# A change to a kernel

A Trainium2 kernel in Tile. Each change is traced through the code before it is run; then its result is given, and at the end why.

## The inputs

From the reference program:

~~~python
D_MODEL = 1024
BATCH = 1
SEQ = 512
DEPTH = 1
DEC_BATCH = 8
DEC_SEQ = 1
PAST_LEN = 4096
PAGE_SIZE = 128
POOL_WINDOWS = (2, 4, 8, 16)
N_POOL_GROUPS = len(POOL_WINDOWS)
POOL_GROUP_DIM = D_MODEL // 8
POOL_DIM = N_POOL_GROUPS * POOL_GROUP_DIM
POOL_STATE = max(POOL_WINDOWS) - 1
SSD_HEAD_DIM = 64
SSD_HEADS = D_MODEL // SSD_HEAD_DIM
SSD_DIM = SSD_HEADS * SSD_HEAD_DIM
SSD_GROUPS = 2
SSD_STATE = 128
SSD_CONV = 4
SSD_CHUNK = 128
CONV_DIM = SSD_DIM + 2 * SSD_GROUPS * SSD_STATE
MIX_DIM = POOL_DIM + SSD_DIM
IN_DIM = POOL_DIM + SSD_DIM + CONV_DIM + SSD_HEADS
FFN_DIM = 2816
EPS = 1e-6
kernel_name = "hymba_pool_ssd_macaron_step"
_drawn_inputs = setup_inputs
def setup_inputs(seed: int = 0) -> dict:
    key = jax.random.key(seed)
    ks = jax.random.split(key, 24)
    f32 = jnp.float32
    nrm = lambda k, shape, s: jax.random.normal(k, shape, f32) * s
    gain = lambda k, shape: 1.0 + 0.05 * jax.random.normal(k, shape, f32)
    dt0 = jnp.exp(jax.random.uniform(ks[13], (DEPTH, SSD_HEADS), f32,
                                     np.log(1e-3).astype(np.float32), np.log(1e-1).astype(np.float32)))
    return {
        "x_prompt": nrm(ks[0], (BATCH, SEQ, D_MODEL), 1.0),
        "x_sample": nrm(ks[1], (DEC_BATCH, DEC_SEQ, D_MODEL), 1.0),
        "state_pool": nrm(ks[2], (DEPTH, DEC_BATCH, POOL_STATE, POOL_DIM), 1.0),
        "state_conv": nrm(ks[3], (DEPTH, DEC_BATCH, SSD_CONV - 1, CONV_DIM), 1.0),
        "state_ssm": nrm(ks[4], (DEPTH, DEC_BATCH, SSD_HEADS, SSD_HEAD_DIM, SSD_STATE), 0.1),
        "ffn1_norm": gain(ks[5], (DEPTH, D_MODEL)),
        "ffn1_w_gate": nrm(ks[6], (DEPTH, D_MODEL, FFN_DIM), D_MODEL ** -0.5),
        "ffn1_w_up": nrm(ks[7], (DEPTH, D_MODEL, FFN_DIM), D_MODEL ** -0.5),
        "ffn1_w_down": nrm(ks[8], (DEPTH, FFN_DIM, D_MODEL), FFN_DIM ** -0.5),
        "mix_norm": gain(ks[9], (DEPTH, D_MODEL)),
        "w_in": nrm(ks[10], (DEPTH, D_MODEL, IN_DIM), D_MODEL ** -0.5),
        "w_pool": nrm(ks[11], (DEPTH, N_POOL_GROUPS, POOL_GROUP_DIM, POOL_GROUP_DIM), POOL_GROUP_DIM ** -0.5),
        "pool_scale": gain(ks[12], (DEPTH, POOL_DIM)),
        "conv_w": nrm(ks[14], (DEPTH, SSD_CONV, CONV_DIM), SSD_CONV ** -0.5),
        "conv_b": nrm(ks[15], (DEPTH, CONV_DIM), 0.01),
        "dt_bias": dt0 + jnp.log(-jnp.expm1(-dt0)),
        "a_log": jnp.log(jax.random.uniform(ks[16], (DEPTH, SSD_HEADS), f32, 1.0, 16.0)),
        "d_skip": gain(ks[17], (DEPTH, SSD_HEADS)),
        "ssd_norm": gain(ks[18], (DEPTH, SSD_DIM)),
        "w_out": nrm(ks[19], (DEPTH, MIX_DIM, D_MODEL), MIX_DIM ** -0.5),
        "ffn2_norm": gain(ks[20], (DEPTH, D_MODEL)),
        "ffn2_w_gate": nrm(ks[21], (DEPTH, D_MODEL, FFN_DIM), D_MODEL ** -0.5),
        "ffn2_w_up": nrm(ks[22], (DEPTH, D_MODEL, FFN_DIM), D_MODEL ** -0.5),
        "ffn2_w_down": nrm(ks[23], (DEPTH, FFN_DIM, D_MODEL), FFN_DIM ** -0.5),
        "final_norm": gain(jax.random.fold_in(key, 99), (D_MODEL,)),
    }
def setup_inputs(seed=0):
    import zlib
    import numpy as np
    out = dict(_drawn_inputs(seed))
    spreads = {}
    factors = {'pool_scale': 3.169, 'conv_b': 3.067, 'd_skip': 2.942, 'ffn2_norm': 3.977}
    for name, (base, spread) in spreads.items():
        noise = np.random.default_rng([zlib.crc32(name.encode()), seed]).standard_normal(out[name].shape)
        drawn = base * np.exp(spread * noise) if base else spread * noise
        out[name] = __import__('jax').numpy.asarray(drawn.astype(out[name].dtype))
    for name, factor in factors.items():
        out[name] = (out[name] * factor).astype(out[name].dtype)
    return out
~~~

## The kernel

This version passes the check below. Parts that the changes do not touch are left out, as marked.

~~~python
from contextlib import ExitStack
import numpy as np
import concourse.bass as bass
import concourse.tile as tile
from concourse import mybir
from concourse._compat import with_exitstack
F32 = mybir.dt.float32
F32R = mybir.dt.float32r
AF = mybir.ActivationFunctionType
ALU = mybir.AluOpType
PSUM = bass.MemoryType.PSUM
DRAM = bass.MemoryType.DRAM
P = 128
D = 1024
SEQ = 512
NS = 8
NT = SEQ + NS
HB = NT // 2
HALVES = (slice(0, HB), slice(HB, NT))
KD = D // P
FFN = 2816
KF = FFN // P
EPS = 1e-6
NH = 16
CH = 128
NC = SEQ // CH
WINDOWS = (2, 4, 8, 16)
PAST = 15
NX = 8
CHUNKS = (8, 8, 6)
NG = 9
ON_ACT = 4
CONV_PLAN = (
    "b0 b1 d0 b2 b3 x0 x1 v0 d1 x2 x3 d2 X0 p0 y0 c0 A0 p1 x4 m0 x5 B0 c1 p2 m1 A1 x6 c2 p3 A2 B1 x7 "
    "c3 X1 m2 A3 B2 e0"
)
GATE_PLAN = (
    "s2 A4 z0 B3 z1 s2 m3 z2 s2 B4 z3 s2 A5 G0 z4 B5 A6 z5 s2 s2 z6 s2 A7 z7 B6 s2 o0 H0 o1 B7 G1 o2 "
    "o3 g0 g1 H1 g2 g3"
)
LAST_PLAN = "h0 h2 h1 n0 h3 n1 n2 n3"
SAMPLE_U = 3 + SEQ
LU = SAMPLE_U + 4 * NS
SAMPLE_P = PAST + SEQ
LP = SAMPLE_P + 16 * NS
VEC = {}
_o = 0
for _n, _w in (("ffn1_norm", KD), ("mix_norm", KD), ("ffn2_norm", KD), ("final_norm", KD), ("pool_scale", 4),
               ("conv_w", 48), ("conv_b", 12), ("ssd_norm", NX), ("d_skip", NX), ("a_log", NX)):
    VEC[_n] = _o
    _o += _w
NVEC = _o
@with_exitstack
def tile_trunk_step(ctx: ExitStack, tc: tile.TileContext, ins: dict, outs: dict):
    nc = tc.nc
    def pool(name, side, **kw):
        return tc.alloc_tile_pool(name=name, bufs=1, side=side, reuse_waits="tile", **kw)
    cst = ctx.enter_context(tc.tile_pool(name="cst", bufs=1, side="left"))
    act = ctx.enter_context(tc.tile_pool(name="act", bufs=1, side="left"))
    wp = ctx.enter_context(tc.tile_pool(name="wp", bufs=3, side="right"))
    tmp = ctx.enter_context(tc.tile_pool(name="tmp", bufs=3, side="right"))
    dr = ctx.enter_context(tc.tile_pool(name="dr", bufs=1, space=DRAM))
    ps = [None]
    def bank(name):
        return ps[0].tile([P, 512], F32, tag="ps", name=name)
    vx = act.tile([P, NVEC + KD * NT], F32, tag="h", name="h")
    vec = vx[:, :NVEC]
    h = vx[:, NVEC:].rearrange("p (d t) -> p d t", d=KD)
    def v(name, i, n=P):
        return vec[:n, VEC[name] + i : VEC[name] + i + 1]
    ones = cst.tile([P, P], F32, tag="ones", name="ones")
    nc.vector.memset(ones, 1.0)
    eps = cst.tile([P, 1], F32, tag="eps", name="eps")
    nc.vector.memset(eps, EPS)
    def raw_pair(name):
        return wp.tile([P, 2, 1024], F32, tag="raw", bufs=2, name=f"raw_{name}")
    half = []
    def raw_tile(name):
        if not half:
            t = raw_pair(name)
            half.extend([t[:, 1], t[:, 0]])
        return half.pop()
    def split(src, n, name, hp, nb, tags):
        hi, lo = (hp.tile([P, 1024], F32R, tag=t, bufs=nb, name=f"{t}_{name}")[:, :n] for t in tags)
        h, l = hi, lo
        if len(src.shape) == 3:
            h, l = (t.rearrange("p (j c) -> p j c", j=src.shape[1]) for t in (hi, lo))
        nc.scalar.copy(h, src)
        nc.vector.tensor_tensor(out=l, in0=src, in1=h.bitcast(F32), op=ALU.subtract)
        return hi, lo
    def load_unit(src, n, name):
        raw = raw_tile(name)[:, :n]
        nc.sync.dma_start(out=raw, in_=src)
        return split(raw, n, name, wp, 3, ("whi", "wlo"))
    def mm3(ps, whi, wlo, xhi, xlo, start, stop, **kw):
        nc.tensor.matmul(ps, whi, xhi, start=start, stop=False, **kw)
        nc.tensor.matmul(ps, whi, xlo, start=False, stop=False, **kw)
        nc.tensor.matmul(ps, wlo, xhi, start=False, stop=stop, **kw)
    def ws(w, k, m=P):
        return w[:, k * m : (k + 1) * m]
    def stat(name):
        return (act.tile([P, NT], F32, tag="acc", name=f"acc_{name}"),
                act.tile([P, NT], F32, tag="r", name=f"r_{name}"))
    def new_x(xp, name):
        xh = xp.tile([P, KD, NT], F32R, tag="xa", bufs=2, name=f"xh_{name}")
        xl = xp.tile([P, KD, NT], F32R, tag="xa", bufs=2, name=f"xl_{name}")
        return xh, xl, *stat(name)
    def prep(nx, norm, d, hs, name):
        xh, xl, acc, _ = nx
        g = v(norm, d)
        nc.scalar.activation(out=xh[:, d, hs], in_=h[:, d, hs], func=AF.Copy, scale=g)
        nc.vector.scalar_tensor_tensor(out=xl[:, d, hs], in0=h[:, d, hs], scalar=g, in1=xh[:, d, hs].bitcast(F32),
                                       op0=ALU.mult, op1=ALU.subtract)
        sumsq(acc, d, hs, name)
    def sumsq(acc, d, hs, name):
        n = hs.stop - hs.start
        if d == 0:
            nc.scalar.activation(out=acc[:, hs], in_=h[:, d, hs], func=AF.Square)
        else:
            sq = tmp.tile([P, HB], F32, tag="ta", name=f"sq_{name}_{d}")
            nc.scalar.activation(out=sq[:, :n], in_=h[:, d, hs], func=AF.Square)
            nc.vector.tensor_tensor(out=acc[:, hs], in0=acc[:, hs], in1=sq[:, :n], op=ALU.add)
    def squares(nx, wx, d, name):
        if d == 0:
            nc.scalar.activation(out=nx[2], in_=h[:, d], func=AF.Square)
            return
        sq = wx.tile([P, 2, HB], F32, tag="tg", bufs=2, name=f"sq_{name}_{d}").rearrange("p b t -> p (b t)")
        nc.scalar.activation(out=sq, in_=h[:, d], func=AF.Square)
        nc.vector.tensor_tensor(out=nx[2], in0=nx[2], in1=sq, op=ALU.add)
    def rstd(r, acc, hs, width, name):
        ps = bank(f"psr_{name}")[:, : hs.stop - hs.start]
        for k, sq in enumerate(acc):
            nc.tensor.matmul(ps, ones, sq, start=k == 0, stop=k == len(acc) - 1)
        nc.scalar.activation(out=r[:, hs], in_=ps, func=AF.Sqrt, bias=eps, scale=1.0 / width)
        nc.vector.reciprocal(out=r[:, hs], in_=r[:, hs])
    def rstds(nx, name):
        for b, hs in enumerate(HALVES):
            rstd(nx[3], [nx[2][:, hs]], hs, D, f"{name}{b}")
    def new_xt(xp, name):
        return (xp.tile([P, KD // 2, 7, HB], F32R, tag="xth", name=f"xth_{name}"),
                xp.tile([P, KD // 2, 7, HB], F32R, tag="xtl", name=f"xtl_{name}"), *stat(name))
    def scaled(gp, nb, norm, j, name):
        xg = gp.tile([P, 4, HB], F32, tag="g", bufs=nb, name=f"xg_{name}{j}")
        for d, out in ((j, xg[:, 0::3]), (j + KD // 2, xg[:, 1:3])):
            nc.scalar.activation(out=out, in_=h[:, d].rearrange("p (b t) -> p b t", b=2), func=AF.Copy,
                                 scale=v(norm, d))
        return xg
    def prep_pair(nx, gp, nb, xg, j, name):
        xth, xtl, _, _ = nx
        xd = gp.tile([P, 4, HB], F32, tag="g", bufs=nb, name=f"xd_{name}{j}")
        nc.vector.tensor_tensor(out=xd[:, 0:2], in0=xg[:, 0::2], in1=xg[:, 3:4].to_broadcast([P, 2, HB]),
                                op=ALU.subtract)
        nc.vector.scalar_tensor_tensor(out=xd[:, 2], in0=xd[:, 1], scalar=-1.0, in1=xg[:, 0], op0=ALU.mult,
                                       op1=ALU.subtract)
        nc.vector.scalar_tensor_tensor(out=xd[:, 3], in0=xd[:, 2], scalar=-1.0, in1=xg[:, 1], op0=ALU.mult,
                                       op1=ALU.subtract)
        for s, t in ((xg[:, 0:3], slice(0, 3)), (xd, slice(3, 7))):
            nc.scalar.copy(xth[:, j, t], s)
            nc.vector.tensor_tensor(out=xtl[:, j, t], in0=s, in1=xth[:, j, t].bitcast(F32), op=ALU.subtract)
    class Ffn:
        def __init__(self, nx, i, wx, gp, direct):
            self.nx, self.i, self.wx, self.gp, self.direct = nx, i, wx, gp, direct
            self.w, self.A, self.BE, self.ac, self.g, self.tg, self.raw, self.banks = ({} for _ in range(8))
        def plain_load(self, f, j=None):
            if f not in self.raw:
                self.raw[f] = raw_pair(f"{self.i}_{f}")
            src = ins[f"w{self.i}gu"]
            for u in range(2):
                if j is None:
                    nc.sync.dma_start(out=self.raw[f][:, u], in_=src[2 * f + u])
                    continue
                q = (t.rearrange("p (q c) -> p q c", q=2)[:, :, j * P : j * P + P]
                     for t in (self.raw[f][:, u], src[2 * f + u]))
                nc.sync.dma_start(out=next(q), in_=next(q))
        def plain(self, f, xg, j, us=(0, 1)):
            for u in us:
                if (f, u) not in self.banks:
                    n = f"P{self.i}_{f}{u}"
                    if f == 1 and u == 0:
                        bs = [ps[0].tile([P, 512], F32, tag="A", bufs=2, name=f"{n}{b}") for b in range(2)]
                    else:
                        t = ps[0].tile([P, 2, 512], F32, tag="BE", bufs=2, name=n)
                        bs = [t[:, 0], t[:, 1]]
                    self.banks[f, u] = bs
                for q in range(2):
                    for b, slot in enumerate(((0, 1), (3, 2))):
                        nc.tensor.matmul(self.banks[f, u][b][:, :HB], ws(self.raw[f][:, u], j + 4 * q), xg[:, slot[q]],
                                         start=j == q == 0, stop=j == 3 and q == 1, skip_group_check=True)
        def plain_out(self, f):
            tg = self.wx.tile([P, 2, HB], F32, tag="tg", bufs=2, name=f"tg{self.i}_{f}")
            g = self.g[f] = self.gp.tile([P, 2, 2, HB], F32R, tag="g", bufs=NG, name=f"g{self.i}_{f}")
            for b, hs in enumerate(HALVES):
                nc.vector.tensor_tensor(out=tg[:, b], in0=self.banks[f, 0][b][:, :HB], in1=self.nx[3][:, hs], op=ALU.mult)
            nc.scalar.activation(out=tg, in_=tg, func=AF.Silu)
            for b in range(2):
                nc.vector.scalar_tensor_tensor(out=tg[:, b], in0=self.banks[f, 1][b][:, :HB], scalar=-1.0, in1=tg[:, b],
                                               op0=ALU.mult, op1=ALU.mult)
            nc.scalar.copy(g[:, 0], tg)
            nc.vector.tensor_tensor(out=g[:, 1], in0=tg, in1=g[:, 0].bitcast(F32), op=ALU.subtract)
        def load(self, f):
# ... lines 201 to 206 left out
            s1 = wx.tile([P, 2, 512], F32, tag="sw", bufs=2, name=f"s1_{n}")
            s2 = wx.tile([P, 2, 512], F32, tag="sw", bufs=2, name=f"s2_{n}")
            up0 = raw[:, 1, :512].unsqueeze(1).to_broadcast([P, 2, 512])
            diag = bass.AP(up0.tensor, up0.offset - 1024, [up0.ap[0], (1536, 2), up0.ap[2]])
            nc.vector.tensor_tensor(out=s1, in0=diag, in1=up0, op=ALU.add)
            nc.vector.tensor_tensor(out=s2[:, 0], in0=s1[:, 1], in1=raw[:, 0, :512], op=ALU.add)
# ... lines 213 to 217 left out
        def product(self, f, p):
            js = range(KD // 2)
            if f not in self.A:
                self.load(f)
                n = f"{self.i}_{f}"
                self.A[f] = ps[0].tile([P, 512], F32, tag="A", bufs=2, name=f"A{n}")
                self.BE[f] = ps[0].tile([P, 2, 512], F32, tag="BE", bufs=2, name=f"BE{n}")
                self.ac[f] = [self.wx.tile([P, 2, HB], F32, tag="ac", bufs=3, name=f"ac{n}_{q}") for q in range(2)]
            slot, dst, opens = {1: (0, 0, True), 2: (1, 1, True), 5: (3, 2, True), 6: (5, 0, False),
                                3: (2, 2, False), 7: (4, 0, False), 4: (6, 0, False)}[p]
            out = self.A[f] if dst == 0 else self.BE[f][:, dst - 1]
            (whi, wlo), k0 = self.w[f][p]
            xth, xtl = self.nx[:2]
            for j in js:
                mm3(out[:, :HB], ws(whi, k0 + j), ws(wlo, k0 + j), xth[:, j, slot], xtl[:, j, slot], opens and j == 0,
                    j == KD // 2 - 1, skip_group_check=True)
            a, c = self.ac[f]
            keep = {1: a[:, 0], 6: a[:, 1], 7: c[:, 0], 5: c[:, 1]}.get(p)
            if keep is not None:
                nc.scalar.copy(keep, out[:, :HB])
            if p == 7:
                nc.vector.tensor_tensor(out=c[:, 0], in0=c[:, 0], in1=c[:, 1], op=ALU.add)
        def gates(self, f):
            tg = self.tg[f] = self.wx.tile([P, 2, HB], F32, tag="tg", bufs=2, name=f"tg{self.i}_{f}")
            nc.vector.tensor_tensor(out=tg, in0=self.BE[f][:, :, :HB], in1=self.ac[f][0], op=ALU.add)
            nc.vector.tensor_tensor(out=tg, in0=tg, in1=self.nx[3].rearrange("p (b t) -> p b t", b=2), op=ALU.mult)
            nc.scalar.activation(out=tg, in_=tg, func=AF.Silu)
            nc.vector.tensor_tensor(out=tg[:, 1], in0=self.ac[f][1][:, 0], in1=tg[:, 1], op=ALU.mult)
        def close(self, f):
            tg = self.tg[f]
            nc.vector.tensor_tensor(out=tg[:, 0], in0=self.A[f][:, :HB], in1=tg[:, 0], op=ALU.mult)
            g = self.g[f] = self.gp.tile([P, 2, 2, HB], F32R, tag="g", bufs=NG, name=f"g{self.i}_{f}")
            nc.scalar.copy(g[:, 0], tg)
            nc.vector.tensor_tensor(out=g[:, 1], in0=tg, in1=g[:, 0].bitcast(F32), op=ALU.subtract)
        def scales(self):
            rstds(self.nx, f"f{self.i}")
            self.rn = self.wx.tile([P, NT], F32, tag="rn", bufs=1, name=f"rn{self.i}")
            nc.vector.tensor_scalar(out=self.rn, in0=self.nx[3], scalar1=-0.5, scalar2=None, op0=ALU.mult)
        def rest(self, before, last_chunk):
            lo = 0
            for c, n in enumerate(CHUNKS):
                hi = lo + n
                last = hi == KF
# ... lines 261 to 272 left out
        def step(self, f):
            if f not in self.A:
                self.product(f, 1)
            if f - 1 not in self.g and f > self.direct:
                self.product(f - 1, 4)
                self.close(f - 1)
            for p in (5, 6, 3, 7, 2):
                self.product(f, p)
            self.gates(f)
        def down(self, c, lo, hi, after):
            n = hi - lo
            banks, units = {}, {}
            def part(d, ks):
                if d not in units:
                    units[d] = load_unit(ins[f"w{self.i}d"][d, :, lo * P : hi * P], n * P, f"{self.i}d{d}_{c}")
                    banks[d] = ps[0].tile([P, 2, 512], F32, tag="BE", bufs=2, name=f"dn{self.i}_{d}_{c}")
                wh, wl = units[d]
                for b in range(2):
                    for k in ks:
                        g = self.g[lo + k]
                        mm3(banks[d][:, b, :HB], ws(wh, k), ws(wl, k), g[:, 0, b], g[:, 1, b], k == 0, k == n - 1)
            def done(d):
                t = self.wx.tile([P, 2, HB], F32, tag="tg", bufs=2, name=f"td{self.i}_{d}_{c}")
                hd = h[:, d].rearrange("p (b t) -> p b t", b=2)
                nc.vector.tensor_tensor(out=t, in0=banks[d][:, :, :HB], in1=self.rn.rearrange("p (b t) -> p b t", b=2),
                                        op=ALU.mult)
                if after is None:
                    nc.vector.tensor_tensor(out=hd, in0=t, in1=hd, op=ALU.add)
                    return
                for b, hs in enumerate(HALVES):
                    nc.vector.tensor_tensor(out=h[:, d, hs], in0=t[:, b], in1=h[:, d, hs], op=ALU.add)
                    after(d, b, hs)
# ... lines 305 to 316 left out
    def ffn_psum(name):
        ps[0] = tc.alloc_tile_pool(name=name, bufs=2, space=PSUM, reuse_waits="tile")
# ... lines 319 to 324 left out
    for j in range(KD // 2):
        for d in (j, j + KD // 2):
            q = slice(NVEC + d * NT if d else 0, NVEC + (d + 1) * NT)
            nc.sync.dma_start(out=vx[:, q], in_=ins["x"][:, q])
        ffn1.plain_load(0, j)
# ... lines 330 to 345 left out
    def before1():
        xt1.release()
        xa.append(pool("xa", "left"))
    def after1(d, b, hs):
        if not nx2:
            nx2.append(new_x(xa[0], "mx"))
        prep(nx2[0], "mix_norm", d, hs, f"mx{d}{b}")
# ... lines 353 to 357 left out
    def open_f2():
        ps[0].release()
        ffn_psum("ppf2")
        f2["wx"], f2["xt"] = pool("wx2", "right"), pool("xt2", "right")
        f2["xg"] = pool("xg2", "right")
        f2["ffn"] = Ffn(new_xt(f2["xt"], "f2"), 2, f2["wx"], None, 1)
    def fin(d, b, hs):
        nx = f2["ffn"].nx
        if b:
            squares(nx, f2["wx"], d, "f2")
        j = d - KD // 2
        if j >= 0 and b:
            f2[j] = scaled(f2["xg"], 4, "ffn2_norm", j, "f2")
    def fill(j):
        if not j:
            f2["ffn"].plain_load(0)
        f2["ffn"].plain(0, f2[j], j)
        prep_pair(f2["ffn"].nx, f2["xg"], 4, f2[j], j, "f2")
    ps[0] = tc.alloc_tile_pool(name="ppm", bufs=8, space=PSUM, reuse_waits="tile")
    mixer(tc, ins, outs, dict(locals()))
# ... lines 378 to 382 left out
    last = act.tile([P, NT], F32, tag="acc", name="acc_last")
    rl = act.tile([P, NT], F32, tag="r", name="r_last")
    res = []
    def before2():
        f2["xt"].release()
        f2["hg"] = pool("hg", "right")
        res.append(f2["hg"].tile([P, KD, NT], F32, tag="hg", name="hg"))
    def after2(d, b, hs):
        hg = res[0]
        if (d, b) == (KD - 1, 1):
            sq = tmp.tile([P, HB], F32, tag="ta", name="sq_last")
            nc.scalar.activation(out=sq, in_=h[:, d, hs], func=AF.Square)
            nc.vector.tensor_scalar(out=hg[:, d, hs], in0=h[:, d, hs], scalar1=v("final_norm", d), scalar2=None,
                                    op0=ALU.mult)
            finish(1, sq)
            return
        sumsq(last, d, hs, f"l{d}{b}")
        nc.scalar.activation(out=hg[:, d, hs], in_=h[:, d, hs], func=AF.Copy, scale=v("final_norm", d))
        if (d, b) == (KD - 1, 0):
            finish(0)
    def finish(b, sq=None):
        hs, hg = HALVES[b], res[0]
        ps = bank(f"psl{b}")
        nc.tensor.matmul(ps[:, :HB], ones, last[:, hs], start=True, stop=sq is None)
        if sq is not None:
            nc.tensor.matmul(ps[:, :HB], ones, sq, start=False, stop=True)
        nc.scalar.activation(out=rl[:, hs], in_=ps[:, :HB], func=AF.Sqrt, bias=eps, scale=1.0 / D)
        cuts = (hs.start, hs.start + HB // 2, hs.stop)
        for t in (slice(cuts[0], cuts[1]), slice(cuts[1], cuts[2])):
            n = t.stop - t.start
            tc.keep_in_program_order(nc.vector.reciprocal(out=rl[:, t], in_=rl[:, t]))
# ... lines 414 to 421 left out
def mixer(tc, ins, outs, e):
    nc = tc.nc
    cst, act, wp, tmp, dr, pool = (e[x] for x in ("cst", "act", "wp", "tmp", "dr", "pool"))
    bank, load_unit, mm3, ws, v, rstd, rstds, vec, h, nx2, raw_tile, open_f2, fin, fill = (
        e[x] for x in ("bank", "load_unit", "mm3", "ws", "v", "rstd", "rstds", "vec", "h", "nx2", "raw_tile",
                       "open_f2", "fin", "fill"))
# ... lines 428 to 430 left out
    ident = cst.tile([P, P], F32, tag="ident", name="ident")
    nc.sync.dma_start(out=ident, in_=ins["ident"])
    tri = cst.tile([P, P], F32, tag="tri", name="tri")
    nc.sync.dma_start(out=tri, in_=ins["tri"])
    sel = cst.tile([48, NH], F32, tag="sel", name="sel")
    nc.sync.dma_start(out=sel, in_=ins["sel"])
    rcnt = cst.tile([P, PAST], F32, tag="rcnt", name="rcnt")
    nc.sync.dma_start(out=rcnt, in_=ins["rcnt"])
    hv = cst.tile([P, 2, NH], F32, tag="hv", name="hv")
    nc.sync.dma_start(out=hv, in_=ins["hv"])
    spool = mp.tile([P, 4, NS, PAST], F32, tag="spool", name="spool")
    nc.sync.dma_start(out=spool, in_=ins["state_pool"])
    sconv = mp.tile([P, 12, NS, 3], F32, tag="sconv", name="sconv")
    nc.sync.dma_start(out=sconv, in_=ins["state_conv"])
    X = mp.tile([P, NX, NT], F32, tag="X", name="X")
    BC = mp.tile([P, 4, NT], F32, tag="BC", name="BC")
    npp = mp.tile([P, 4, PAST], F32, tag="npp", name="npp")
    ncp = mp.tile([P, 12, 3], F32, tag="ncp", name="ncp")
    def inproj(src, name):
        wh, wl = load_unit(src, D, f"in{name}")
        bs = [bank(f"in{name}{b}") for b in range(2)]
        for b, hs in enumerate(HALVES):
            for k in range(KD):
                mm3(bs[b][:, :HB], ws(wh, k), ws(wl, k), xh[:, k, hs], xl[:, k, hs], k == 0, k == KD - 1)
        return bs
    def evac(bs, buf, off, soff, sstep):
        nb = SEQ - HB
        nc.vector.tensor_tensor(out=buf[:, off : off + HB], in0=bs[0][:, :HB], in1=r[:, :HB], op=ALU.mult)
        nc.vector.tensor_tensor(out=buf[:, off + HB : off + SEQ], in0=bs[1][:, :nb], in1=r[:, HB:SEQ], op=ALU.mult)
        nc.vector.tensor_tensor(out=buf[:, soff : soff + sstep * (NS - 1) + 1 : sstep], in0=bs[1][:, nb:HB],
                                in1=r[:, SEQ:NT], op=ALU.mult)
    wdt = raw_tile("dt")[:, : KD * NH].rearrange("p (k h) -> p k h", k=KD)
    nc.sync.dma_start(out=wdt, in_=ins["w_dt"])
    w48 = wp.tile([P, 1024], F32R, tag="whi", name="w48")[:, : KD * 48].rearrange("p (k h) -> p k h", k=KD)
    nc.gpsimd.memset(w48.bitcast(F32), 0.0)
    nc.scalar.copy(w48[:, :, :NH], wdt)
    nc.vector.tensor_tensor(out=w48[:, :, 32:48], in0=wdt, in1=w48[:, :, :NH].bitcast(F32), op=ALU.subtract)
    dtb = [bank(f"dt{b}") for b in range(2)]
    for b, hs in enumerate(HALVES):
        for k in range(KD):
            if k:
                nc.tensor.matmul(dtb[b][:NH, :HB], w48[:, k, :NH], xl[:, k, hs], start=False, stop=False)
            nc.tensor.matmul(dtb[b][:48, :HB], w48[:, k], xh[:, k, hs], start=k == 0, stop=k == KD - 1)
            if not k:
                nc.tensor.matmul(dtb[b][:NH, :HB], w48[:, k, :NH], xl[:, k, hs], start=False, stop=False)
    rstds(nx2[0], "mx")
    dv = mp.tile([48, NT], F32, tag="h0", bufs=2, name="dv")
    for b, hs in enumerate(HALVES):
        nc.vector.tensor_tensor(out=dv[:, hs], in0=dtb[b][:48, :HB], in1=r[:48, hs], op=ALU.mult)
    tok = mp.tile([P, 2, NC + 1, NH], F32, tag="tok", name="tok")
    scr_dt = dr.tile([NH, NS], F32, name="scr_dt")
    scr_acs = dr.tile([NC * NH, CH], F32, name="scr_acs")
    shp = [P, NC + 1, NH]
    def token_dt():
        ps = bank("psdv")
        for c in range(NC + 1):
            n = min(CH, NT - c * CH)
            nc.tensor.matmul(ps[:n, c * NH : (c + 1) * NH], dv[:, c * CH : c * CH + n], sel, start=True, stop=True)
        v_, e_, s_, q_ = (mp.tile(shp, F32, tag=f"dt{n}", name=f"dt_{n}") for n in "vesq")
        dt = tok[:, 0]
        nc.vector.memset(v_[:, NC], 0.0)
        nc.vector.tensor_tensor(out=v_[:, :NC], in0=ps[:, : NC * NH].rearrange("p (c h) -> p c h", c=NC),
                                in1=hv[:, 0:1].to_broadcast([P, NC, NH]), op=ALU.add)
        nc.vector.tensor_tensor(out=v_[:NS, NC], in0=ps[:NS, NC * NH : (NC + 1) * NH], in1=hv[:NS, 0], op=ALU.add)
        nc.scalar.activation(out=e_, in_=v_, func=AF.Abs)
        nc.scalar.activation(out=e_, in_=e_, func=AF.Exp, scale=-1.0)
        am = cst.tile([P, NH], F32, tag="am", name="am")
        tc.keep_in_program_order(nc.scalar.activation(out=am, in_=hv[:, 1], func=AF.Exp))
        nc.vector.tensor_scalar(out=s_, in0=e_, scalar1=2.0, scalar2=None, op0=ALU.add)
        nc.vector.reciprocal(out=s_, in_=s_)
        nc.vector.tensor_tensor(out=s_, in0=s_, in1=e_, op=ALU.mult)
        nc.vector.tensor_tensor(out=q_, in0=s_, in1=s_, op=ALU.mult)
# ... lines 503 to 507 left out
        dta = mp.tile([P, NC, NH], F32, tag="dta", name="dta")
        nc.vector.tensor_tensor(out=dta, in0=dt[:, :NC], in1=am.unsqueeze(1).to_broadcast([P, NC, NH]), op=ALU.mult)
        return dta
    def token_acs(dta):
        ps = bank("psacs")
        nc.tensor.matmul(ps[:, : NC * NH], tri, dta.rearrange("p c h -> p (c h)"), start=True, stop=True)
        nc.tensor.transpose(ps[:NH, 128 : 128 + NS], tok[:NS, 0, NC], ident[:NS, :NS])
        nc.scalar.activation(out=tok[:, 1, :NC], in_=ps[:, : NC * NH].rearrange("p (c h) -> p c h", c=NC),
                             func=AF.Copy, scale=-1.0)
        dts = mp.tile([NH, NS], F32, tag="dts", name="dts")
        nc.scalar.copy(dts, ps[:NH, 128 : 128 + NS])
        nc.sync.dma_start(out=scr_dt, in_=dts)
    def head_acs():
        ps = bank("psah")
        nc.tensor.transpose(ps[: NC * NH, :CH], tok[:, 1, :NC].rearrange("p c h -> p (c h)"), ident)
        ach = mp.tile([NC * NH, CH], F32, tag="ach", name="ach")
        nc.scalar.copy(ach, ps[: NC * NH, :CH])
        nc.sync.dma_start(out=scr_acs, in_=ach)
    def conv(i, bs, dst):
        U = cv[0].tile([P, LP], F32, tag="cu", bufs=6, name=f"U{i}")
        A = cv[0].tile([P, LP], F32, tag="cu", bufs=6, name=f"A{i}")
# ... lines 529 to 533 left out
        def w(j):
            return v("conv_w", 4 * i + j)
        nc.scalar.activation(out=A[:, :n], in_=U[:, 0:n], func=AF.Identity, scale=w(0), bias=v("conv_b", i))
        for j in range(1, 4):
            nc.vector.scalar_tensor_tensor(out=A[:, :n], in0=U[:, j : j + n], scalar=w(j), in1=A[:, :n],
# ... lines 539 to 544 left out
    catp = mp.tile([P, 2, 4, NT], F32R, tag="catp", name="catp")
    wph = mp.tile([P, NT], F32R, tag="wph", name="wph")[:, :512]
    wpo = mp.tile([P, 512], F32R, tag="wpo", name="wpo")
    def pool_weights():
        wpl = raw_tile("wpl")[:, :512]
        nc.sync.dma_start(out=wpl, in_=ins["w_pool"])
        nc.scalar.copy(wph, wpl)
        nc.vector.tensor_tensor(out=wpo, in0=wpl, in1=wph.bitcast(F32), op=ALU.subtract)
    def pooling(g):
        w = WINDOWS[g]
        bs = inproj(ins["w_in"][12 + g], f"p{g}")
        U = cv[0].tile([P, LP], F32, tag="cu", bufs=6, name=f"PU{g}")
# ... lines 557 to 561 left out
        while step < w:
            nxt = cv[0].tile([P, LP], F32, tag="cu", bufs=6, name=f"PW{g}_{step}")
            lo = 2 * step - 1
            nc.gpsimd.tensor_tensor(out=nxt[:, lo:LP], in0=cur[:, lo:LP], in1=cur[:, lo - step : LP - step], op=ALU.add)
            cur, step = nxt, 2 * step
        first = slice(PAST, PAST + w - 1)
        sx = slice(SAMPLE_P + PAST, LP, 16)
        nc.gpsimd.tensor_tensor(out=cur[:, first], in0=cur[:, first], in1=rcnt[:, : w - 1], op=ALU.mult)
        held["pool"] = nc.gpsimd.tensor_tensor(out=cur[:, first], in0=cur[:, first], in1=U[:, first], op=ALU.subtract)
        nc.gpsimd.tensor_copy(npp[:, g], U[:, SEQ : SEQ + PAST])
        nc.gpsimd.tensor_copy(spool[:, g], us[:, :, 1:16])
        def centre():
            for q in (slice(PAST + w - 1, PAST + SEQ), sx):
                nc.vector.scalar_tensor_tensor(out=cur[:, q], in0=cur[:, q], scalar=1.0 / w, in1=U[:, q],
                                               op0=ALU.mult, op1=ALU.subtract)
            for q, t in ((slice(PAST, PAST + SEQ), slice(0, SEQ)), (sx, slice(SEQ, NT))):
                nc.scalar.copy(catp[:, 0, g, t], cur[:, q])
                nc.vector.tensor_tensor(out=catp[:, 1, g, t], in0=cur[:, q], in1=catp[:, 0, g, t].bitcast(F32),
                                        op=ALU.subtract)
        def mix():
            for b, hs in enumerate(HALVES):
                ps = bank(f"pm{g}{b}")
                mm3(ps[:, :HB], ws(wph, g), ws(wpo, g), catp[:, 0, g, hs], catp[:, 1, g, hs], True, True)
                sc = v("pool_scale", g)
                nc.scalar.activation(out=catp[:, 0, g, hs], in_=ps[:, :HB], func=AF.Copy, scale=sc)
                nc.vector.scalar_tensor_tensor(out=catp[:, 1, g, hs], in0=ps[:, :HB], scalar=sc,
                                               in1=catp[:, 0, g, hs].bitcast(F32), op0=ALU.mult, op1=ALU.subtract)
        return centre, mix
    sdt = mp.tile([P, NX, NS], F32, tag="sdt", name="sdt")
    sdec = mp.tile([P, NX, NS], F32, tag="sdec", name="sdec")
    sxdt = mp.tile([P, NX, NS], F32, tag="sxdt", name="sxdt")
    ysm = mp.tile([P, NX, NS], F32, tag="ysm", name="ysm")
    scr_bc = dr.tile([NS, 512], F32, name="scr_bc")
    def sample_decay():
        for j in range(2):
            nc.sync.dma_start(
                out=sdt[64 * j : 64 * j + 64],
                in_=scr_dt.rearrange("(q j) t -> j q t", j=2)[j].unsqueeze(0).to_broadcast([64, NX, NS]))
        aexp = cst.tile([P, NX], F32, tag="aexp", name="aexp")
        tc.keep_in_program_order(nc.scalar.activation(out=aexp, in_=vec[:, VEC["a_log"] : VEC["a_log"] + NX], func=AF.Exp))
        nc.vector.tensor_tensor(out=sdec, in0=sdt, in1=aexp.unsqueeze(2).to_broadcast([P, NX, NS]), op=ALU.mult)
        nc.scalar.activation(out=sdec, in_=sdec, func=AF.Exp, scale=-1.0)
    def sample_bc():
        bcs = bank("bcs")
        for j in range(4):
            nc.tensor.transpose(bcs[:NS, j * P : (j + 1) * P], BC[:, j, SEQ:NT], ident)
        bct = mp.tile([NS, 512], F32, tag="ho", bufs=2, name="bct")
        nc.scalar.copy(bct, bcs[:NS, :])
        nc.sync.dma_start(out=scr_bc, in_=bct)
    def sample_x(g):
        gs = slice(4 * g, 4 * g + 4)
        nc.vector.tensor_tensor(out=sxdt[:, gs], in0=sdt[:, gs], in1=X[:, gs, SEQ:NT], op=ALU.mult)
    def sample(b, g):
        gs = slice(4 * g, 4 * g + 4)
        shp = [P, 4, P]
        bcb = mp.tile([P, 2, P], F32, tag="bcb", bufs=2, name=f"bcb{b}{g}")
        nc.sync.dma_start(out=bcb, in_=scr_bc.rearrange("b (a g n) -> b g a n", a=2, g=2)[b, g].unsqueeze(0)
                          .to_broadcast([P, 2, P]))
        h0 = mp.tile(shp, F32, tag="h0", bufs=2, name=f"h0_{b}{g}")
        nc.sync.dma_start(out=h0, in_=ins["state_ssm"][:, b, gs])
        o = mp.tile(shp, F32, tag="ho", bufs=2, name=f"ho_{b}{g}")
        for q in range(4):
            j = 4 * g + q
            nc.scalar.activation(out=o[:, q], in_=bcb[:, 0], func=AF.Copy, scale=sxdt[:, j, b : b + 1])
            nc.vector.scalar_tensor_tensor(out=h0[:, q], in0=h0[:, q], scalar=sdec[:, j, b : b + 1], in1=o[:, q],
                                           op0=ALU.mult, op1=ALU.add)
# ... lines 628 to 631 left out
    hst = mp.tile([P, 2, 512], F32, tag="hst", name="hst")
    pair = {}
    def ssd_a(c, g):
        cs = slice(c * CH, (c + 1) * CH)
        pb = bank(f"pb{c}{g}")
        nc.tensor.transpose(pb[:, :P], BC[:, g, cs], ident)
        nc.tensor.matmul(pb[:, P : 2 * P], BC[:, g, cs], BC[:, 2 + g, cs], start=True, stop=True)
        bt = mp.tile([P, P], F32, tag="bt", bufs=3, name=f"bt{c}{g}")
        nc.scalar.copy(bt, pb[:, :P])
        scm = mp.tile([P, P], F32, tag="scm", bufs=3, name=f"scm{c}{g}")
        nc.vector.tensor_tensor(out=scm, in0=pb[:, P : 2 * P], in1=tri, op=ALU.mult)
        px = bank(f"px{c}{g}")
        for q in range(4):
            nc.tensor.transpose(px[:, q * P : (q + 1) * P], X[:, 4 * g + q, cs], ident)
        ab = mp.tile([P, 8, P], F32, tag="ab", bufs=3, name=f"ab{c}{g}")
        nc.sync.dma_start(out=ab, in_=scr_acs[c * NH + 8 * g : c * NH + 8 * g + 8].unsqueeze(0).to_broadcast([P, 8, P]))
        dtc = tok[:, 0, c, 8 * g : 8 * g + 8]
        atc = tok[:, 1, c, 8 * g : 8 * g + 8]
        we = mp.tile([P, 8], F32, tag="we", bufs=2, name=f"we{c}{g}")
        nc.gpsimd.tensor_tensor(out=we, in0=ab[:, :, CH - 1], in1=atc, op=ALU.subtract)
        nc.scalar.activation(out=we, in_=we, func=AF.Exp)
        E = cd = None
        if c > 0:
            E = mp.tile([P, 4, P], F32, tag="E", bufs=2, name=f"E{c}{g}")
            for j in range(2):
                nc.scalar.activation(out=E[64 * j : 64 * j + 64], in_=ab[64 * j : 64 * j + 64, j::2, :], func=AF.Exp)
            cd = mp.tile([P, 8], F32, tag="cd", bufs=2, name=f"cd{c}{g}")
            nc.scalar.activation(out=cd, in_=ab[:, :, CH - 1], func=AF.Exp)
        G = ab
        for q in range(ON_ACT):
            nc.scalar.activation(out=G[:, q], in_=ab[:, q], func=AF.Relu, scale=-1.0, bias=atc[:, q : q + 1])
        for q in range(ON_ACT, 8):
            nc.vector.tensor_scalar(out=G[:, q], in0=ab[:, q], scalar1=atc[:, q : q + 1], scalar2=0.0,
                                    op0=ALU.subtract, op1=ALU.min)
        nc.scalar.activation(out=G[:, :ON_ACT], in_=G[:, :ON_ACT], func=AF.Exp, scale=-1.0)
        held["exp"] = nc.scalar.activation(out=G[:, ON_ACT:], in_=G[:, ON_ACT:], func=AF.Exp)
        xdt = mp.tile([P, 8, 64], F32, tag="xdt", bufs=2, name=f"xdt{c}{g}")
        nc.vector.tensor_tensor(out=xdt, in0=px.rearrange("p (a b) -> p a b", a=8),
                                in1=dtc.unsqueeze(2).to_broadcast([P, 8, 64]), op=ALU.mult)
        xw = mp.tile([P, 8, 64], F32, tag="xw", bufs=2, name=f"xw{c}{g}")
        nc.gpsimd.tensor_tensor(out=xw, in0=xdt, in1=we.unsqueeze(2).to_broadcast([P, 8, 64]), op=ALU.mult)
        nc.vector.tensor_tensor(out=G, in0=G, in1=scm.unsqueeze(1).to_broadcast([P, 8, P]), op=ALU.mult)
        pair[c, g] = bt, xdt, xw, G, E, cd
    def ssd_b(c, g):
        cs = slice(c * CH, (c + 1) * CH)
        bt, xdt, xw, G, E, cd = pair[c, g]
        if c > 0:
            yo = bank(f"yo{c}{g}")
            for q in range(4):
                nc.tensor.matmul(yo[:, q * P : (q + 1) * P], hst[:, g, q * P : (q + 1) * P], BC[:, 2 + g, cs],
                                 start=True, stop=True)
        pst = bank(f"pst{c}{g}")
        nc.tensor.matmul(pst, bt, xw.rearrange("p a b -> p (a b)"), start=True, stop=True)
        yd = bank(f"yd{c}{g}")
        for q in range(8):
            nc.tensor.matmul(yd[64 * (q % 2) : 64 * (q % 2) + 64, (q // 2) * P : (q // 2 + 1) * P], xdt[:, q],
                             G[:, q], start=True, stop=True)
        if c == 0:
            nc.scalar.copy(hst[:, g], pst)
        else:
            hv8 = hst[:, g].rearrange("p (a b) -> p a b", a=8)
            nc.gpsimd.tensor_tensor(out=hv8, in0=hv8, in1=cd.unsqueeze(2).to_broadcast([P, 8, 64]), op=ALU.mult)
            nc.vector.tensor_tensor(out=hst[:, g], in0=pst, in1=hst[:, g], op=ALU.add)
        yr = yd.rearrange("p (q l) -> p q l", q=4)
# ... lines 696 to 698 left out
            yr = E
        for q in range(4):
            nc.vector.scalar_tensor_tensor(out=X[:, 4 * g + q, cs], in0=X[:, 4 * g + q, cs],
                                           scalar=v("d_skip", 4 * g + q), in1=yr[:, q], op0=ALU.mult, op1=ALU.add)
    zbox = []
    def zproj(j):
        if not zbox:
            zbox.append(cv[0].tile([P, NX, NT], F32, tag="zs", name="zs"))
        bs = inproj(ins["w_in"][16 + j], f"z{j}")
        for b, hs in enumerate(HALVES):
            nc.vector.tensor_tensor(out=zbox[0][:, j, hs], in0=bs[b][:, :HB], in1=r[:, hs], op=ALU.mult)
    def wout(cat, j, d2, fin=None):
        wh, wl = load_unit(ins["w_out"][j, d2], 1024, f"wo{j}{d2}")
        for d in (2 * d2, 2 * d2 + 1):
            for b, hs in enumerate(HALVES):
                ps = bank(f"wo{j}_{d}{b}")
                for k in range(4):
                    i = (d % 2) * 4 + k
                    mm3(ps[:, :HB], ws(wh, i), ws(wl, i), cat[:, 0, k, hs], cat[:, 1, k, hs], k == 0, k == 3)
                nc.vector.tensor_tensor(out=h[:, d, hs], in0=ps[:, :HB], in1=h[:, d, hs], op=ALU.add)
                if fin is not None:
                    fin(d, b, hs)
    cats = {}
    def gate(g):
        zs = zbox[0]
        gs = slice(4 * g, 4 * g + 4)
        with tc.issue_after(held["exp"].ins):
            nc.scalar.activation(out=zs[:, gs], in_=zs[:, gs], func=AF.Silu)
        for q in range(4):
            i = 4 * g + q
            nc.vector.scalar_tensor_tensor(out=X[:, i, SEQ:NT], in0=X[:, i, SEQ:NT], scalar=v("d_skip", i),
                                           in1=ysm[:, i], op0=ALU.mult, op1=ALU.add)
            nc.vector.tensor_tensor(out=zs[:, i], in0=X[:, i], in1=zs[:, i], op=ALU.mult)
    def gate_out(g):
        zs = zbox[0]
        ry = mp.tile([P, NT], F32, tag="wph", name=f"yr{g}")
        acc = act.tile([P, NT], F32, tag="acc", name=f"yacc{g}")
        for b, hs in enumerate(HALVES):
            sq = [acc[:, hs]] + [tmp.tile([P, HB], F32, tag="ta", name=f"ysq{g}{q}{b}") for q in range(1, 4)]
            for q in range(4):
                nc.scalar.activation(out=sq[q], in_=zs[:, 4 * g + q, hs], func=AF.Square)
            rstd(ry, sq, hs, 512, f"y{g}{b}")
        cat = cats[g] = xa.tile([P, 2, 4, NT], F32R, tag="xa", bufs=2, name=f"catg{g}")
        for q in range(4):
            i = 4 * g + q
            gn = v("ssd_norm", i)
            nc.vector.tensor_tensor(out=zs[:, i], in0=zs[:, i], in1=ry, op=ALU.mult)
            nc.scalar.activation(out=cat[:, 0, q], in_=zs[:, i], func=AF.Copy, scale=gn)
            nc.vector.scalar_tensor_tensor(out=cat[:, 1, q], in0=zs[:, i], scalar=gn, in1=cat[:, 0, q].bitcast(F32),
                                           op0=ALU.mult, op1=ALU.subtract)
    smp = [(b, g) for g in range(2) for b in range(NS)]
    def samples(n):
        for _ in range(n):
            if smp:
                with tc.issue_after(held["pool"].ins):
                    sample(*smp.pop(0))
    pooled, box = [], {}
    def ssd(c):
        return c % NC, c // NC
    def outs_a():
        nc.sync.dma_start(out=outs["ncp"], in_=ncp)
        nc.sync.dma_start(out=outs["ncs"], in_=sconv)
        nc.sync.dma_start(out=outs["npp"], in_=npp)
        nc.sync.dma_start(out=outs["nps"], in_=spool)
    stages = {
        "b": lambda j: conv(8 + j, inproj(ins["w_in"][j], f"bc{j}"), BC[:, j]),
        "x": lambda j: conv(j, inproj(ins["w_in"][4 + j], f"x{j}"), X[:, j]),
        "d": lambda j: box.update(dta=token_dt()) if j == 0 else (token_acs(box["dta"]), sample_decay()) if j == 1 else head_acs(),
        "v": lambda j: pool_weights(),
        "y": lambda j: sample_bc(),
        "X": sample_x,
        "p": lambda j: pooled.append(pooling(j)),
        "c": lambda j: pooled[j][0](),
        "m": lambda j: pooled[j][1](),
        "s": samples,
        "A": lambda j: ssd_a(*ssd(j)),
        "B": lambda j: ssd_b(*ssd(j)),
        "z": zproj,
# ... lines 777 to 784 left out
    def run(plan):
        for t in plan.split():
            stages[t[0]](int(t[1:]))
# ... lines 788 to 797 left out
def _feat(a):
    n = a.shape[-1] // P
    return np.moveaxis(a.reshape(*a.shape[:-1], n, P), (-1, -2), (0, 1))
def _units(w):
    k, m = w.shape
    return np.ascontiguousarray(w.reshape(k // P, P, m // P, P).transpose(2, 1, 0, 3).reshape(m // P, P, k))
def _layout(i):
# ... lines 805 to 836 left out
    a["sel"] = np.concatenate([np.eye(NH), np.zeros((NH, NH)), np.eye(NH)]).astype(np.float32)
    a["tri"] = np.triu(np.ones((P, P), np.float32))
    a["rcnt"] = c(np.broadcast_to((1.0 / np.arange(1, PAST + 1)).astype(np.float32), (P, PAST)))
    return a
_OUTS = {"y": (P, KD, NT), "npp": (P, 4, PAST), "ncp": (P, 12, 3), "nsp": (P, D), "nps": (P, 4, NS, PAST),
         "ncs": (P, 12, NS, 3), "nss": (P, NS, NX, P)}
def kernel(**inputs):
# ... lines 844 to 847 left out
    ins = {n[3:]: nc.dram_tensor(n, a.shape, mybir.dt.from_np(a.dtype), kind="ExternalInput").ap()
           for n, a in arrays.items()}
    outs = {n: nc.dram_tensor(f"out_{n}", s, F32, kind="ExternalOutput").ap() for n, s in _OUTS.items()}
    with tile.TileContext(nc, schedule_with_timeline_sim=True) as tc:
        tile_trunk_step(tc, ins, outs)
    res = _run(nc, [arrays], core_ids=[0]).results[0]
    o = {n: np.asarray(res[f"out_{n}"]) for n in _OUTS}
    def rows(t):
        t = np.moveaxis(t, (1, 0), (-2, -1))
        return np.ascontiguousarray(t.reshape(*t.shape[:-2], -1))
# ... lines 858 to 869 left out
~~~

## The check

Each version is built for the chip and then run in the instruction-level simulator with its race detector on. The run must end, and the outputs must be finite and agree with the reference within bounds. A version can fail by a data race, a semaphore race, a deadlock, NaN or inf, wrong values, a read of memory that it has not written, or a refusal by the build. The simulator fills memory that was never written with NaN and refuses most reads of bytes that still belong to an earlier tile. Tile gives a tile its slot at its first write; tiles of one tag take their slots in the order in which the code first writes them, while other ready work may be reordered; a deadlock over slots is found when the kernel is built. The race detector takes semaphore waits and drains, with what follows from them, as order. Queue order serves between TensorE's matmuls and transposes, except in the row-tile case below; on another engine it does not order a compute instruction's write after an earlier compute instruction's read, whatever the distance. It also counts as data races, when nothing orders them, two engines on one PSUM bank and 32-partition quadrant, reads included; two matmuls from different row tiles of one tiling mode into one bank and quadrant; and two Pool instructions in which different Q7 cores both read or both write the same 16 partitions, the cores being counted from each operand's start partition. A wait on an engine's compute instruction covers its earlier compute instructions. Most reads of SBUF or PSUM bytes last written under another tensor's name are refused, padding included.

## Change 1, to the kernel above

~~~diff
--- before.py
+++ after.py
@@ -16,6 +16,7 @@
 NS = 8
 NT = SEQ + NS
 HB = NT // 2
+QB = NT // 4
 HALVES = (slice(0, HB), slice(HB, NT))
 KD = D // P
 FFN = 2816
@@ -72,6 +73,10 @@
     nc.vector.memset(ones, 1.0)
     eps = cst.tile([P, 1], F32, tag="eps", name="eps")
     nc.vector.memset(eps, EPS)
+    pick = cst.tile([P, 4], F32, tag="pick", name="pick")
+    nc.vector.memset(pick, 0.0)
+    for q in range(4):
+        nc.vector.memset(pick[32 * q : 32 * q + 32, q : q + 1], 1.0 / 32)
     def raw_pair(name):
         return wp.tile([P, 2, 1024], F32, tag="raw", bufs=2, name=f"raw_{name}")
     half = []
@@ -127,15 +132,23 @@
         sq = wx.tile([P, 2, HB], F32, tag="tg", bufs=2, name=f"sq_{name}_{d}").rearrange("p b t -> p (b t)")
         nc.scalar.activation(out=sq, in_=h[:, d], func=AF.Square)
         nc.vector.tensor_tensor(out=nx[2], in0=nx[2], in1=sq, op=ALU.add)
-    def rstd(r, acc, hs, width, name):
-        ps = bank(f"psr_{name}")[:, : hs.stop - hs.start]
-        for k, sq in enumerate(acc):
-            nc.tensor.matmul(ps, ones, sq, start=k == 0, stop=k == len(acc) - 1)
-        nc.scalar.activation(out=r[:, hs], in_=ps, func=AF.Sqrt, bias=eps, scale=1.0 / width)
-        nc.vector.reciprocal(out=r[:, hs], in_=r[:, hs])
+    def rstd(r, acc, width, name):
+        sums = bank(f"psr_{name}")
+        for q in range(4):
+            for k, sq in enumerate(acc):
+                nc.tensor.matmul(sums[32 * q : 32 * q + 32, :QB], ones[:, :32], sq[:, q * QB : q * QB + QB],
+                                 start=k == 0, stop=k == len(acc) - 1)
+        rq = tmp.tile([P, HB], F32, tag="ta", name=f"rq_{name}")[:, :QB]
+        nc.scalar.activation(out=rq, in_=sums[:, :QB], func=AF.Sqrt, bias=eps, scale=1.0 / width)
+        nc.vector.reciprocal(out=rq, in_=rq)
+        for b, hs in enumerate(HALVES):
+            wide = bank(f"psw_{name}{b}")
+            for q in (2 * b, 2 * b + 1):
+                nc.tensor.matmul(wide[:, q % 2 * QB : q % 2 * QB + QB], pick[:, q : q + 1].to_broadcast([P, P]), rq,
+                                 start=True, stop=True)
+            nc.scalar.copy(r[:, hs], wide[:, :HB])
     def rstds(nx, name):
-        for b, hs in enumerate(HALVES):
-            rstd(nx[3], [nx[2][:, hs]], hs, D, f"{name}{b}")
+        rstd(nx[3], [nx[2]], D, name)
     def new_xt(xp, name):
         return (xp.tile([P, KD // 2, 7, HB], F32R, tag="xth", name=f"xth_{name}"),
                 xp.tile([P, KD // 2, 7, HB], F32R, tag="xtl", name=f"xtl_{name}"), *stat(name))
@@ -732,12 +745,10 @@
     def gate_out(g):
         zs = zbox[0]
         ry = mp.tile([P, NT], F32, tag="wph", name=f"yr{g}")
-        acc = act.tile([P, NT], F32, tag="acc", name=f"yacc{g}")
-        for b, hs in enumerate(HALVES):
-            sq = [acc[:, hs]] + [tmp.tile([P, HB], F32, tag="ta", name=f"ysq{g}{q}{b}") for q in range(1, 4)]
-            for q in range(4):
-                nc.scalar.activation(out=sq[q], in_=zs[:, 4 * g + q, hs], func=AF.Square)
-            rstd(ry, sq, hs, 512, f"y{g}{b}")
+        sq = [X[:, 4 * g + q] for q in range(4)]
+        for q in range(4):
+            nc.scalar.activation(out=sq[q], in_=zs[:, 4 * g + q], func=AF.Square)
+        rstd(ry, sq, 512, f"y{g}")
         cat = cats[g] = xa.tile([P, 2, 4, NT], F32R, tag="xa", bufs=2, name=f"catg{g}")
         for q in range(4):
             i = 4 * g + q
~~~

### Trace

1. The diff, hunk by hunk.
- Hunk 1 adds `QB = NT // 4` = 130. `NT` = 520 and `HB` = 260, so `2 * QB` = `HB`.
- Hunk 2 adds `pick` [128, 4] fp32 in `cst`, with one VectorE memset to 0 and four memsets of 1/32 on partitions `32*q : 32*q+32`, column q.
- Hunk 3 rewrites `rstd`: a PSUM tile `sums` written per quadrant, an SBUF tile `rq` (pool `tmp`, tag `ta`), two PSUM tiles `wide`, a ScalarE copy into `r[:, hs]`. `rstds` makes one call instead of two. Tag `ps` now gives three tiles per call.
- Hunk 4, in `gate_out`: `yacc` (tag `acc`) and the `ysq` tiles (tag `ta`) go away. The squares are written into `X[:, 4*g+q]` over all 520 columns.

2. `pick`. The first memset covers all bytes. The later ones start at partitions 0, 32, 64 and 96 and are writes after a write on one tile, which Tile tracks. Every element is written before any matmul reads it. Growth is 32 bytes per partition.

3. `sums` values. The stationary operand `ones[:, :32]` is [128, 32] and the output is [32, 130].
- q=0: partitions 0-31, tokens 0-129.
- q=1: partitions 32-63, tokens 130-259.
- q=2: partitions 64-95, tokens 260-389.
- q=3: partitions 96-127, tokens 390-519.

Each output row is the sum over 128 partitions, so all 520 tokens are covered once and 130 columns fit in the 512 of a bank.

4. Does one quadrant's `start=True` wipe another's partial sum? The Trainium skill, page "PSUM — Partial Sum Buffer", states that the first-matmul flag clears bits in the bank only on the quadrants the matmul writes, and that groups in different quadrants of one bank are independent. The k loop is innermost: in `gate_out` q=0 runs k=0..3 (start at 0, stop at 3) before q=1 opens, and matmuls complete in program order. No groups interleave.

5. Is the placement legal, and do the four writes collide? The Trainium skill, page "TensorE: Matmul & The Clock Gate", states that an output at partitions `32j:32j+32` selects the column tile, with positions 0, 32, 64 and 96, and reports a 4×4 packing measured. The same page's XBUS note calls quadrant 3 unsupported in one table; that note concerns bus selection, and the placement rule lists 96 explicitly. All four matmuls read 128 rows from partition 0, so they share a row tile, and queue order serves between them.

6. `rq`. `Sqrt` reads `sums[:, :QB]`: 128 partitions × 130 columns, all written in step 3. `bias=eps` is [128, 1]. The reciprocal runs in place on the same 130 columns. Columns 130-259 of the tile are never read. The ScalarE read follows all four groups through the tile's dependencies.

7. `wide` values. The output is `out[m, n] = sum_k pick[k, q] * rq[k, n]`, which is 32 equal terms times 1/32, so the value of quadrant q appears on every partition up to rounding. The other 96 rows are finite, since `eps` keeps the root positive, and they are multiplied by 0.
- b=0: q=0 to columns 0-129, q=1 to 130-259; tokens 0-259 match `HALVES[0]`.
- b=1: q=2 to columns 0-129, q=3 to 130-259; tokens 260-519 match `HALVES[1]`.

The second `start=True` clears bits, not data, and the first group is closed by then. `nc.scalar.copy(r[:, hs], wide[:, :HB])` reads exactly the 260 written columns. All of `r` is written on 128 partitions as before, including `r[:48, hs]` read for `dv`.

8. The stationary operand `pick[:, q : q + 1].to_broadcast([P, P])`. Its dim 0 steps one row over 128 partitions, and the free dim has step 0 and count 128. It reads only column q, 4-byte aligned at offset 4q. The operand is fp32 in SBUF, and the free step stays inside the partition's row. Whether a step of 0 is accepted for a stationary fp32 operand, the Trainium skill does not say. No printed line shows a refusal, so this stays an open risk and not a finding.

9. PSUM slots in the mixer, pool `ppm`, `bufs=8`. At `rstds(nx2[0], "mx")` the two `dtb` tiles are live until `dv` reads them, and `dv` needs `r`. Live tiles: 2 + `sums` + 2 `wide` = 5 of 8. Later `inproj` banks are first written after these in code order, so they cannot take the slots ahead of `wide`. In `gate_out` the three tiles are released by `Sqrt` and the copies, none of which needs a later tile.

10. PSUM slots in the FFN pools, `bufs=2`. Tag `A` takes 2 banks, `BE` 2 × 2 banks and `ps` 2 banks, 8 in all, unchanged. In `scales`, `sums` takes slot 0 and `wide` b=0 takes slot 1. `wide` b=1 needs slot 0, which frees once `Sqrt` has read `sums`. That read depends only on the `sums` matmuls, issued earlier, and `wide` b=1 needs `rq` in any case. There is no cycle. The call sites of `scales` are left out.

11. Tag `ta`, `bufs=3`, shape unchanged. `rq` waits at most for earlier `sq` tiles, whose adds into `acc` precede the `sums` matmuls. It is released after four matmuls. Removing `ysq` and `yacc` drops only waits on those slots; `last` follows the previous `acc` tile as before, whose last readers are the `sums` matmuls.

12. Overwriting `X[:, 4g:4g+4]`: is any reader left? The printed readers of group g are `sample_x`, `ssd_a` (transposes), `ssd_b` (in place) and `gate`.
- Group 0: `X0`, `A0`-`A3` and `B0`-`B2` are in `CONV_PLAN`; `B3` and then `G0` come in `GATE_PLAN` before `H0`.
- Group 1: `X1`, `A4`-`A7`, `B4`-`B7` and `G1` all precede `H1`.

The table entries for `G` and `H` are left out. `gate_out` reads `zs` as `gate` leaves it, so it follows `gate(g)`, the last printed reader of that part of `X`. `H0` precedes `B7`, but `B7` is (c=3, g=1) and touches `X[:, 4:8]` only. The writes use the name `X` itself and cover all 520 columns that the matmuls read. Tile adds the wait of the ScalarE write on the earlier VectorE and TensorE reads. The width 512 and the sum over four tiles of 128 features are unchanged.

13. Weighing. No step produced a race, an unwritten read, a slot cycle or a wrong index. The riskiest new access is the overwrite `nc.scalar.activation(out=sq[q], ...)` into `X`, closed by `nc.vector.tensor_tensor(out=zs[:, i], in0=X[:, i], ...)` in `gate` standing before it in plan order. The remaining doubts are build-time ones: the zero-step stationary operand of step 8 and the output at partition 96 of step 5. Neither follows from a printed line, so the version is expected to pass, with a refusal by the build as the next most likely result.

Verdict before the run: it passes the check (chance of passing: 70 in 100).

### Result

The version passed the check. It also gave the right result on a Trainium2 chip.

## Why change 1 passed

A near version failed with a data race:

~~~text
PsumBankConflict: PSUM bank conflict (core 0): PE WRITE(psw_f10_218) and the earlier PE WRITE(psw_f10_218) both use PSUM bank 5, partitions 0-31, and nothing orders them: the earlier instruction is PE instruction #27 and engine PE is only synchronized with PE instructions through #19. PSUM collision: two Tensor Engine matmuls from different row tiles (stationary operands at SBUF partitions 0 and 32, tiling mode 32x128) write the same PSUM bank quadrant (partitions 0-127 and 0-127) without ordering. The PE array runs different row tiles of one tiling mode concurrently; on trn2 this is NRT error 1004 (PSUM_COLLISION) at 4 or more fp32 columns per matmul and silently wrong sums at 1-2 columns.
[cut]
~~~

From that version to this one:

~~~diff
--- before.py
+++ after.py
@@ -74,4 +74,8 @@
     eps = cst.tile([P, 1], F32, tag="eps", name="eps")
     nc.vector.memset(eps, EPS)
+    pick = cst.tile([P, 4], F32, tag="pick", name="pick")
+    nc.vector.memset(pick, 0.0)
+    for q in range(4):
+        nc.vector.memset(pick[32 * q : 32 * q + 32, q : q + 1], 1.0 / 32)
     def raw_pair(name):
         return wp.tile([P, 2, 1024], F32, tag="raw", bufs=2, name=f"raw_{name}")
@@ -141,6 +145,6 @@
             wide = bank(f"psw_{name}{b}")
             for q in (2 * b, 2 * b + 1):
-                row = slice(32 * q, 32 * q + 1)
-                nc.tensor.matmul(wide[:, q % 2 * QB : q % 2 * QB + QB], ones[row], rq[row], start=True, stop=True)
+                nc.tensor.matmul(wide[:, q % 2 * QB : q % 2 * QB + QB], pick[:, q : q + 1].to_broadcast([P, P]), rq,
+                                 start=True, stop=True)
             nc.scalar.copy(r[:, hs], wide[:, :HB])
     def rstds(nx, name):
~~~

The most fragile place was the broadcast in `rstd`, where two matmuls, q = 2b and 2b+1, write columns 0-129 and 130-259 of one `wide` bank. The near version used `ones[row]` and `rq[row]` with `row = slice(32 * q, 32 * q + 1)`. For b=0 the stationary operands start at partitions 0 and 32, which the message names, with tiling mode 32x128 and tile `psw_f10_218`. Both outputs span partitions 0-127 of bank 5, and only queue order stood between them.

The deciding rule stands in the message and in the Trainium skill, page "PSUM — Partial Sum Buffer": TensorE writes from different row tiles of one tiling mode into one bank and quadrant collide when nothing orders them. The two sources agree, and at 130 columns per matmul both give error 1004 (near version on the chip: not run).

The passing version closes this with `pick[:, q : q + 1].to_broadcast([P, P])` and the whole `rq`. Both operands start at partition 0 and span 128 rows, so every `wide` matmul shares one row tile and queue order serves. The selection moves into the weights: 32 equal terms times 1/32, and 96 finite terms times 0. The `sums` matmuls also contract 128 rows from partition 0, and each q writes its own quadrant.

The trace in hindsight. One detail is false: step 11 says that `rq` waits at most for earlier `sq` tiles, but on the printed lines `rq_f2` directly follows `rq_mx`, `rq_y0` and `rq_y1` in tag `ta` with `bufs=3`, so it takes the slot of an earlier `rq`. That wait is harmless, since each `rq` is released after its four matmuls. Steps 7, 10 and 12 carried the forecast on values, slots and the reuse of `X`. The risk that the near version shows was only half closed: step 5 made the row-tile test for the `sums` matmuls, while step 7 never made it for the two writes into one `wide` bank, and step 13 named the overwrite of `X` as riskiest. The build and the chip run settle both open doubts: the zero-step stationary operand (step 8) and the output at partition 96 (step 5). Steps 10, 11 and 12 rested partly on left-out lines: the calls of `scales`, the order around `last`, and the `G` and `H` entries.

To carry over. When a change puts several matmuls into one PSUM tile, check the start partition and row count of each one's operands, for every such tile. Operands of one tiling mode sliced at different multiples of 32, as here, are different row tiles, and with only queue order between them they collide in a shared bank and quadrant, even on disjoint columns.
